# A change to a kernel

A Trainium2 kernel in raw Bass. Each change is traced through the code before it is run; then its result is given, and at the end why.

## The inputs

From the reference program:

~~~python
D_MODEL = 1024
BATCH = 1
SEQ = 256
DEPTH = 2
N_MIXERS = 2
N_CONV_LAYERS = (DEPTH + 1) // 2
N_ATTN_LAYERS = DEPTH // 2
D_FF = 2816
CONV_WIDTH = 31
N_HEADS = 16
HEAD_DIM = D_MODEL // N_HEADS
D_ATTN = N_HEADS * HEAD_DIM
BLOCK_Q = 128
RMS_EPS = 1e-6
LN_EPS = 1e-5
_first_inputs = first_inputs
_narrow_inputs = first_inputs
DEPTH_2 = 1
MLA_HEADS = 8
MLA_NOPE = 128
MLA_ROPE = 64
MLA_V = 128
Q_LORA = 384
KV_LORA = 256
MOBA_HEADS = 8
MOBA_HD = 128
MOBA_BLOCK = 256
MOBA_TOPK = 3
MOBA_QCHUNK = 32
Q_BLOCK = 128
CONV_W = 3
ROPE_THETA = 10000.0
EPS = 1e-6
NEG = -1e30
N_BRANCH = 2
OFF_QLAT = 0
OFF_KVLAT = OFF_QLAT + Q_LORA
OFF_KPE = OFF_KVLAT + KV_LORA
OFF_MOBA = OFF_KPE + MLA_ROPE
OFF_GATE = OFF_MOBA + 3 * MOBA_HEADS * MOBA_HD
IN_COLS = OFF_GATE + N_BRANCH * D_MODEL
F32 = jnp.float32
DEPTH_3 = 1
ATT_HEADS = 8
ATT_HEAD_DIM = 64
ATT_QK_WIDTH = ATT_HEADS * 2 * ATT_HEAD_DIM
ATT_V_WIDTH = ATT_HEADS * 2 * ATT_HEAD_DIM
SSD_EXPAND = 2
SSD_HEAD_DIM = 64
def setup_inputs(seed=0):
    out = dict(first_inputs(seed))
    for name, value in second_inputs(seed + 1).items():
        if name != "x":
            out[name + "_2"] = value
    for name, value in third_inputs(seed + 2).items():
        if name != "x":
            out[name + "_3"] = value
    return out
def setup_inputs(seed=0):
    import zlib
    import numpy as np
    out = dict(_drawn_inputs(seed))
    spreads = {}
    factors = {'attn_norm_2': 8.0,
     'b_gate_2': 8.0,
     'q_norm_2': 8.0,
     'w_uq_2': 8.0,
     'kv_norm_2': 8.0,
     'w_o_mla_2': 2.685,
     'w_o_moba_2': 2.929,
     'ffn_norm_2': 8.0,
     'conv_b_2': 8.0,
     'conv_b_3': 3.359,
     'ssd_norm_w_3': 3.728,
     'lambda_q1_3': 3.079,
     'lambda_k1_3': 3.336,
     'lambda_q2_3': 3.204,
     'lambda_k2_3': 5.418,
     'subln_w_3': 8.0,
     'norm_ffn_w_3': 2.777,
     'b_group_router_3': 5.216,
     'b_expert_router_3': 8.0,
     'final_norm_w_3': 2.75}
    for name, (base, spread) in spreads.items():
        noise = np.random.default_rng([zlib.crc32(name.encode()), seed]).standard_normal(out[name].shape)
        drawn = base * np.exp(spread * noise) if base else spread * noise
        out[name] = jnp.asarray(drawn.astype(out[name].dtype))
    for name, factor in factors.items():
        out[name] = (out[name] * factor).astype(out[name].dtype)
    return out
~~~

## The kernel

This version passes the check below. Parts that the changes do not touch are left out, as marked.

~~~python
from contextlib import ExitStack
import numpy as np
import concourse.bass as bass
from concourse import mybir
P = 128
T = 2
S = T * P
DM = 1024
KC = DM // P
FF = 2816
FC = FF // P
NSLOT = 4
# ... lines 13 to 16 left out
NEXP, HID = 64, 512
SLOTS = 64
# ... lines 19 to 22 left out
ACT, ALU, AX = mybir.ActivationFunctionType, mybir.AluOpType, mybir.AxisListType.X
# ... lines 24 to 56 left out
FIRST = 2 * P
# ... lines 58 to 86 left out
class Chain:
    def __init__(self, eng, sem):
        self.eng, self.sem = eng, sem
# ... lines 90 to 93 left out
    def __call__(self, ins, done=None):
        sem = done if done is not None else self.sem
# ... lines 96 to 124 left out
        self.both = sb("both", [P, 2 * S])
# ... lines 126 to 128 left out
        self.big = sb("big", [P, 24, S])
# ... lines 130 to 132 left out
        self.row = sb("row", [P, N_ROW])
        self.con = sb("con", [P, CONST_ARRAY.shape[1]])
        self.wk = sb("wk", [P, 9216])
        self.ss = sb("ss", [P, 16])
        self.bank = ps("bank", [P, 8, 512])
# ... lines 138 to 154 left out
    def sem(self, name):
        return self.ctx.enter_context(self.nc.semaphore(name))
    def c(self, name):
        a, b = CONST[name]
        return self.con[:, a:b]
# ... lines 160 to 162 left out
    def r(self, name):
        a, b = ROW[name]
        return self.row[:, a:b]
# ... lines 166 to 174 left out
class Stage:
    TOTAL = {}
    UNITS = 0
# ... lines 178 to 198 left out
    def at(self, sem, value):
        return value + self.base[sem.name]
# ... lines 201 to 220 left out
class Setup(Stage):
# ... lines 222 to 229 left out
    def sp(self, sp):
        k = self.k
        sp.dma_start(self.x, k.arg["x"].rearrange("a (t p) n -> p (a t) n", p=P)).then_inc(k.x_loaded, 16)
        sp.dma_start(k.con[:, 0:FIRST], k.arg["constants"][:, 0:FIRST]).then_inc(self.ones_loaded, 16)
    def act(self, act, chain):
        k, nc = self.k, self.k.nc
        act.dma_start(k.par[:, :], k.arg["params"]).then_inc(k.par_loaded, 16)
        for b in range(4):
            act.wait_ge(self.turned, b + 1)
            nc.scalar.activation(k.xT[:, 2 * b:2 * b + 2, :], pair(k.bank[:, 4 + b, :]), ACT.Copy).then_inc(k.x_done, 1)
# ... lines 240 to 271 left out
class Norm(Stage):
# ... lines 273 to 300 left out
    def square(self, act, b):
        act.wait_ge(self.k.x_done, self.x0 + b + 1)
        self.k.nc.scalar.activation(self.sq(b), self.k.xT[:, 2 * b:2 * b + 2, :], ACT.Square).then_inc(self.sq_ready, 1)
# ... lines 304 to 311 left out
    def gather(self, dve, chain, b):
        acc = self.sq(0)
        dve.wait_ge(self.sq_ready, self.at(self.sq_ready, b + 1))
        chain(self.k.nc.vector.tensor_tensor(acc, acc, self.sq(b), ALU.add), self.acc_ready if b == 3 else None)
# ... lines 316 to 350 left out
class FinalThenNorm(Norm):
    TOTAL = {"h_ready": 4, "sq_ready": 8, "acc_ready": 1, "sum_ready": 1, "mean_ready": 1, "root_ready": 1, "rstd_ready": 1}
    def __init__(self, k, name, final, gains, column=False):
        super().__init__(k, name, None, True, column)
        self.final, self.gains = final, gains
# ... lines 356 to 361 left out
    def act(self, act, chain):
        k, nc = self.k, self.k.nc
        for b in range(4):
            act.wait_ge(k.x_done, self.x0 + b + 1)
            nc.scalar.activation(self.sq(b), k.xT[:, 2 * b:2 * b + 2, :], ACT.Square).then_inc(self.sq_ready, 1)
            for c in range(2):
                last = nc.scalar.activation(self.fsq(b)[:, c, :], k.xT[:, 2 * b + c, :], ACT.Square,
                                            scale=k.p(self.final, 2 * b + c))
# ... lines 370 to 372 left out
    def gather(self, dve, chain, b):
        v = self.k.nc.vector
        dve.wait_ge(self.sq_ready, self.at(self.sq_ready, 2 * b + 2))
        chain(v.tensor_tensor(self.sq(0), self.sq(0), self.sq(b), ALU.add))
        chain(v.tensor_tensor(self.fsq(0), self.fsq(0), self.fsq(b), ALU.add), self.acc_ready if b == 3 else None)
    def dve(self, dve, chain):
# ... lines 379 to 381 left out
        second, first = k.both[:, 0:S], k.both[:, S:2 * S]
# ... lines 383 to 388 left out
    def finish(self, dve, chain):
        k, v = self.k, self.k.nc.vector
        second, first = k.both[:, 0:S], k.both[:, S:2 * S]
# ... lines 392 to 402 left out
        for bank, of in ((5, self.fsq(0)), (4, self.sq(0))):
# ... lines 404 to 406 left out
class TokenNorm(Norm):
    TOTAL = {"h_ready": 4, "sq_ready": 4, "acc_ready": 1, "sum_ready": 1, "mean_ready": 1, "root_ready": 1, "rstd_ready": 1}
    def name_sems(self, sem):
        super().name_sems(sem)
        self.turned = sem("turned")
        self.xn_ready = sem("xn_ready")
    def __init__(self, k, name, gain):
        super().__init__(k, name, gain)
        self.route = None
# ... lines 416 to 434 left out
    def act(self, act, chain):
        k, nc = self.k, self.k.nc
        for b in range(4):
            act.wait_ge(k.x_done, self.x0 + b + 1)
            nc.scalar.activation(self.sq(b), k.xT[:, 2 * b:2 * b + 2, :], ACT.Square).then_inc(self.sq_ready, 1)
        act.wait_ge(self.mean_ready, self.at(self.mean_ready, 1))
        nc.scalar.activation(k.ss[:, 4:6], k.ss[:, 2:4], ACT.Sqrt).then_inc(self.root_ready, 1)
        act.wait_ge(self.rstd_ready, self.at(self.rstd_ready, 1))
        act.wait_ge(self.turned, 1)
        for t in range(T):
            for h in range(2):
                last = nc.scalar.activation(k.xn[:, t, :].rearrange("q (a p) -> q p a", a=KC)[:, h * 64:(h + 1) * 64, :],
# ... lines 447 to 459 stand in the diff
        chain(nc.vector.reciprocal(k.ss[:, 6:8], k.ss[:, 4:6]), self.rstd_ready)
class FinalNorm(Stage):
# ... lines 462 to 471 left out
        self.row, self.experts = row, experts
    def quarter(self, ap, n):
        return ap[:, n // 2, (n % 2) * 512:(n % 2 + 1) * 512]
    def act(self, act, chain):
        k, nc = self.k, self.k.nc
        nc.scalar.activation(k.ss[:, 15:16], k.c("ones")[:, 0:1], ACT.Sqrt)
        def root(t):
# ... lines 479 to 486 stand in the diff
        root(1)
    def variance(self, dve, chain, t):
        k, nc = self.k, self.k.nc
        dve.wait_ge(self.squared, self.at(self.squared, 2 * t + 2))
        chain(nc.vector.scalar_tensor_tensor(k.ss[:, 4 + t:5 + t], k.ss[:, 2 * t:2 * t + 1], EPS6, k.ss[:, 2 * t + 1:2 * t + 2],
                                             ALU.add, ALU.add), self.var_ready)
    def inverse(self, dve, chain, t):
        k, nc = self.k, self.k.nc
        dve.wait_ge(self.root_ready, self.at(self.root_ready, t + 1))
        chain(nc.vector.reciprocal(k.ss[:, 10 + t:11 + t], k.ss[:, 8 + t:9 + t]))
# ... lines 497 to 503 stand in the diff
        self.scale(chain, 0)
        self.variance(dve, chain, 1)
        self.scale(chain, 1)
        self.inverse(dve, chain, 1)
        self.scale(chain, 2)
        self.scale(chain, 3)
    def sp(self, sp):
        k = self.k
        out = k.arg["out"].rearrange("a (t p) n -> p (a t) n", p=P)
        for n in range(4):
            sp.wait_ge(self.scaled, n + 1)
            sp.dma_start(self.quarter(out, n), self.quarter(k.x, n)).then_inc(self.stored, 16)
        sp.wait_ge(self.stored, 64)
class GatedUp(Stage):
    UNITS = FC // 2
# ... lines 519 to 527 left out
        self.norm, self.w = norm, w
# ... lines 529 to 540 left out
        norm = self.norm
# ... lines 542 to 573 left out
        norm = self.norm
# ... lines 575 to 585 left out
class SevenUp(GatedUp):
# ... lines 587 to 596 left out
    def quarter(self, j, half, up):
        return self.k.slot(self.slot_of(j), 0, KC, 512)[:, 4 * half:4 * half + 4, up * 256:(up + 1) * 256]
# ... lines 599 to 622 left out
        k, nc, norm = self.k, self.k.nc, self.norm
# ... lines 624 to 663 left out
    def act(self, act, chain):
        nc = self.k.nc
        def take_p1(n):
            self.multiplied(act, n)
            nc.scalar.activation(self.blocks(n, 5, 1), self.product(n, self.P1), ACT.Copy).then_inc(self.p1_taken, 1)
# ... lines 669 to 719 left out
class ConvUp(GatedUp):
    PAD = S + 2
# ... lines 722 to 750 left out
        norm = self.norm
# ... lines 752 to 774 left out
class Project(Stage):
# ... lines 776 to 779 left out
    def __init__(self, k, name, src, chunks, w, scale=1.0, bias=None, by=None, banks=(4, 5, 6, 7), begun=False):
# ... lines 781 to 783 left out
        self.src, self.chunks, self.w, self.scale, self.bias, self.by = src, chunks, w, scale, bias, by
# ... lines 785 to 791 left out
    def one(self, j, c, o):
# ... lines 793 to 795 left out
        return k.nc.tensor.matmul(k.bank[:, self.banks[o // 2], (o % 2) * S:(o % 2 + 1) * S], w[:, c, o * P:(o + 1) * P],
                                  self.src[:, n, :], start=n == 0 and o % 2 == 0, stop=n == self.chunks - 1,
                                  skip_group_check=True)
# ... lines 799 to 803 left out
    def pe(self, pe):
        k, one = self.k, self.one
        end = self.UNITS - 1
# ... lines 807 to 816 left out
        pe.wait_ge(self.loaded(end), self.loads(end))
# ... lines 818 to 825 left out
    def dve(self, dve, chain):
# ... lines 827 to 835 left out
        for b in range(4):
# ... lines 837 to 841 left out
            nc.vector.scalar_tensor_tensor(x, pair(k.bank[:, self.banks[b], :]), self.scale, x, ALU.mult, ALU.add).then_inc(k.x_done, 1)
            self.then.step(dve, chain, b)
class SevenDown(Project):
    UNITS = 6
# ... lines 846 to 851 left out
        super().__init__(k, name, src, FC, w, scale, by=by)
# ... lines 853 to 865 left out
    def quarter(self, j, half, upper):
        return self.k.slot(self.slot_of(j), half * 2048, self.n(j), DM)[:, :, upper * 512:(upper + 1) * 512]
# ... lines 868 to 898 left out
    def pe(self, pe):
        k, end = self.k, self.UNITS - 2
# ... lines 901 to 937 left out
    def act(self, act, chain):
        act.wait_ge(self.out_ready, self.at(self.out_ready, 1))
        self.k.nc.scalar.activation(self.sum(0), self.out(self.P1), ACT.Copy, scale=self.scale).then_inc(self.p1_taken, 1)
# ... lines 941 to 974 left out
class ConvModule(Stage):
    UNITS = 4
# ... lines 977 to 985 left out
        self.norm = norm
# ... lines 987 to 1028 left out
        norm = self.norm
# ... lines 1030 to 1049 left out
        for c, taps, bank in ((6, range(self.TAPS), 4), (7, range(self.TAPS), 5),
                              (5, range(self.TAPS - self.SHARED, self.TAPS), 6)):
# ... lines 1052 to 1071 left out
    def act(self, act, chain):
        k, nc = self.k, self.k.nc
        def diags(a, b):
            for n in range(a, b):
# ... lines 1076 to 1080 left out
                nc.scalar.activation(self.diag(n), k.c("ident"), ACT.Copy,
                                     scale=k.p("conv_w_dw", j * KC + c)).then_inc(self.diag_ready, 1)
# ... lines 1083 to 1109 left out
        for c in range(KC):
            act.wait_ge(self.scaled, c // 2 + 1)
            nc.scalar.activation(k.big[:, c, :], k.big[:, c, :], ACT.Silu,
                                 bias=k.p("conv_ln_b", c), scale=k.p("conv_ln_g", c)).then_inc(self.hid_done, 1)
# ... lines 1114 to 1166 left out
class Heads(Stage):
    G = 8
    UNITS = 8
# ... lines 1170 to 1173 left out
        self.w, self.cols = w, (q0, k0, v0)
        self.norm, self.h = norm, h
# ... lines 1176 to 1188 left out
    def project_qk(self, pe, g, bank=0):
# ... lines 1190 to 1192 left out
        sem, count = self.qk_free(g)
# ... lines 1194 to 1212 left out
        norm = self.norm
# ... lines 1214 to 1233 left out
class Stick(Heads):
# ... lines 1235 to 1251 left out
    def pe(self, pe):
# ... lines 1253 to 1261 left out
        def suffix(g):
# ... lines 1263 to 1266 left out
            for h in range(2):
                nc.tensor.matmul(k.bank[:, 4 + h, 0:S], k.c("gt"), l1[:, h, 0:S], start=True, stop=False,
                                 skip_group_check=True)
# ... lines 1270 to 1465 left out
        for q, cols in ((0, slice(0, P)), (1, slice(P, TRI))):
# ... lines 1467 to 1571 left out
class Latent(Stage):
    UNITS = 2
# ... lines 1574 to 1579 left out
        self.norm = norm
    def name_sems(self, sem):
        self.lat_ready = sem("lat_ready")
        self.taken = sem("taken")
# ... lines 1584 to 1602 left out
    def row(self, base, n=2):
# ... lines 1604 to 1652 left out
    def variance(self, dve, chain):
        k, nc = self.k, self.k.nc
        v, f = nc.vector, self.norm.factor()
        dve.wait_ge(self.sum_ready, self.at(self.sum_ready, 1))
        for n, o in ((self.NQ, 0), (self.NKV, S)):
            var = self.row(self.VAR)[:, o:o + S]
            chain(v.scalar_tensor_tensor(var, k.bank[:, 7, o:o + S], 1.0 / (n * P), f, ALU.mult, ALU.mult))
            chain(v.tensor_tensor(var, var, f, ALU.mult))
            chain(v.tensor_scalar(var, var, EPS6, None, ALU.add), self.var_ready if o else None)
# ... lines 1662 to 1674 left out
class Mla(Softmax):
    UNITS = 4
# ... lines 1677 to 1722 left out
        bank = self.qk_bank(g)
# ... lines 1724 to 1739 left out
    def scores(self, pe, g):
# ... lines 1741 to 1746 left out
        for cols, qs, n in ((slice(0, P), slice(0, P), P), (slice(P, TRI), slice(P, S), S)):
            first = nc.tensor.matmul(k.bank[:, 3, cols], q[:, qs], kn[:, 0:n], start=True, stop=False)
# ... lines 1749 to 1769 left out
class Merge(Stage):
# ... lines 1771 to 1792 left out
        self.guess = None
# ... lines 1794 to 1825 left out
    def first(self, c):
        return self.order.index((c, 0))
    def quarter(self, c, half, second):
        return self.view(self.first(c), second, KC)[:, 4 * half:4 * half + 4, :]
# ... lines 1830 to 1902 left out
    def dve(self, dve, chain):
# ... lines 1904 to 1912 left out
        for c in range(KC):
# ... lines 1914 to 1923 left out
            if self.per == 2:
                dve.wait_ge(k.w_used, self.used(self.order.index((c, 1))))
# ... lines 1926 to 1931 left out
class Angles(Stage):
# ... lines 1933 to 1940 left out
    def sp(self, sp):
        k = self.k
        sp.dma_start(k.con[:, FIRST:], k.arg["constants"][:, FIRST:]).then_inc(k.con_loaded, 16)
        sp.dma_start(k.row[:, :], k.arg["rows"].to_broadcast([P, N_ROW])).then_inc(k.row_loaded, 16)
# ... lines 1945 to 1987 left out
        self.norm = norm
# ... lines 1989 to 1991 left out
class SubNorm(Stage):
    KIND, TOTAL = "Rms", dict.fromkeys(("squared", "sum_ready", "var_ready", "root_ready"), 1)
    COLS = 8400
# ... lines 1995 to 2040 left out
    def variance(self, dve, chain):
        k, nc = self.k, self.k.nc
        dve.wait_ge(self.sum_ready, self.at(self.sum_ready, 1))
        chain(nc.vector.tensor_scalar(self.columns(0), k.bank[:, 5, 0:2 * self.HEADS], 1.0 / P, EPS5, ALU.mult, ALU.add),
              self.var_ready)
        chain(nc.vector.tensor_scalar(k.ss[:, 14:15], k.p("subln_w_3", 0), 0.8, None, ALU.mult))
# ... lines 2047 to 2049 left out
    def apply(self, dve, b):
# ... lines 2051 to 2053 left out
        nc.vector.scalar_tensor_tensor(x, x, k.ss[:, 14:15], pair(k.bank[:, 5, :]), ALU.mult, ALU.mult).then_inc(self.applied, 1)
class StepSizes(Stage):
    UNITS = 1
# ... lines 2057 to 2068 left out
        self.norm = norm
# ... lines 2070 to 2097 left out
    def row(self, h):
# ... lines 2099 to 2108 left out
        chain(nc.scalar.activation(self.scratch(128, 64), self.scratch(64, 64), ACT.Exp, scale=-1.0))
        chain(nc.scalar.activation(self.scratch(128, 64), self.scratch(128, 64), ACT.Ln, bias=1.0), self.log_ready)
# ... lines 2111 to 2132 left out
class Ssd(Stage):
    G, R, D = 8, 4, 64
    UNITS = 16
# ... lines 2136 to 2140 left out
    PAD, CV, SV, SEG, XT, XDT, XW, CB, ZS, TMP, Y = 0, 1036, 2060, 3084, 4108, 4620, 5132, 5388, 5772, 6284, 7308
# ... lines 2142 to 2258 left out
    def act(self, act, chain):
        k, nc = self.k, self.k.nc
        pad = self.w4(self.PAD, 4 * self.PADW).rearrange("p (a n) -> p a n", a=4)
        def copy_in(g):
# ... lines 2263 to 2265 left out
            for b in range(2):
                nc.scalar.activation(pad[:, 2 * b:2 * b + 2, 3:], k.bank[:, b, :].rearrange("p (a n) -> p a n", a=2),
                                     ACT.Copy).then_inc(self.copied, 1)
# ... lines 2269 to 2278 left out
        def take_yt(g):
            act.wait_ge(self.yt_ready, g + 1)
            for ch in range(2):
                last = nc.scalar.activation(k.big[:, 2 * g + ch, :], k.bank[:, 4, ch * S:(ch + 1) * S], ACT.Copy,
                                            scale=k.p("ssd_norm_w_3", 2 * g + ch))
            last.then_inc(self.yt_taken, 1)
        def load_rows(g):
            for r in range(self.R):
                act.dma_start(self.rows(g, r), self.dt.row(4 * g + r).to_broadcast([P, S])).then_inc(self.rows_loaded[g % 2], 16)
# ... lines 2288 to 2346 left out
        def per_head(cols, g, t=T):
# ... lines 2348 to 2402 left out
class Guess:
    LOGITS, SCR, FIRST, SECOND, BOTH, NEITHER, COLS, SUMS, IDS = 0, 72, 136, 200, 264, 328, 392, 400, 408
# ... lines 2405 to 2409 left out
    def at(self, a, n):
        return self.k.guess[:, a:a + n]
# ... lines 2412 to 2434 left out
    def dve(self, chain):
        k, v = self.k, self.k.nc.vector
        logits, scr, ids = self.at(self.LOGITS, 72), self.at(self.SCR, 64), self.at(self.IDS, 2)
        groups, experts = logits[:, 0:8], logits[:, 8:72]
# ... lines 2439 to 2455 left out
        both = self.at(self.BOTH, 64)
# ... lines 2457 to 2459 left out
class Route(Stage):
    UNITS = 1
# ... lines 2462 to 2464 left out
        self.norm, self.experts = norm, None
    def name_sems(self, sem):
        self.oh_ready = sem("oh_ready")
        self.list_ready = sem("list_ready")
        self.rank_ready = sem("rank_ready")
        self.dest_ready = sem("dest_ready")
        self.row_ready = sem("row_ready")
        self.exp_in = sem("exp_in")
        self.exp_out = sem("exp_out")
        self.rows_taken = sem("rows_taken")
        self.eid_ready = sem("eid_ready")
# ... lines 2476 to 2492 left out
    def pe(self, pe):
        k, nc = self.k, self.k.nc
        pe.wait_ge(self.oh_ready, 1)
        for t in range(T):
            last = nc.tensor.matmul(k.bank[:, 7, 0:64], k.c("ones"), k.oh[:, 2, t, :], start=t == 0, stop=t == 1)
# ... lines 2498 to 2507 stand in the diff
        pe.wait_ge(self.experts.xs_taken, KC)
        for b, src in ((5, k.dest), (6, k.wgt)):
# ... lines 2510 to 2512 left out
        last.then_inc(self.row_ready, 1)
    def act(self, act, chain):
        k, nc = self.k, self.k.nc
        act.wait_ge(self.exp_in, 1)
# ... lines 2517 to 2522 stand in the diff
    def dve(self, dve, chain):
        k, nc = self.k, self.k.nc
        v = nc.vector
        sm, wk = k.small, k.wk
        def tt(out, a, b, op, done=None):
            chain(v.tensor_tensor(out, a, b, op), done)
        def cols(a, n):
            return sm[:, a:a + n]
# ... lines 2531 to 2559 left out
        first_max(el, 64, cols(6, 2), k.oh[:, 0, :, :], scr)
        chain(v.scalar_tensor_tensor(el, k.oh[:, 0, :, :], -3e30, el, ALU.mult, ALU.add))
        first_max(el, 64, cols(8, 2), k.oh[:, 1, :, :], scr)
        tt(k.oh[:, 2, :, :], k.oh[:, 0, :, :], k.oh[:, 1, :, :], ALU.add, self.oh_ready)
# ... lines 2564 to 2586 stand in the diff
        slots = wk[:, 800:928].rearrange("p (t n) -> p t n", t=T)
        ranks = k.drow[:, 0:128].rearrange("p (t n) -> p t n", t=T)
        tokens, counts = wk[:, 528:592], k.drow[:, 128:192]
        chain.mark(v.tensor_copy(ranks, rank))
        chain(v.tensor_copy(counts, cnt))
        chain(v.tensor_tensor_scan(tokens, counts, zero, 0.0, ALU.add, ALU.add))
        tt(tokens, tokens, counts, ALU.subtract)
        tt(slots, every(tokens), ranks, ALU.add)
        for c in range(2):
# ... lines 2596 to 2601 stand in the diff
        tt(first, big, end, ALU.mult)
        chain(v.tensor_reduce(cols(3, 1), first, AX, ALU.max))
# ... lines 2604 to 2620 stand in the diff
        tt(shift, base, both, ALU.mult)
        chain(v.scalar_tensor_tensor(shift, second, float(SLOTS), shift, ALU.mult, ALU.subtract))
        tt(slots, every(base), ranks, ALU.add)
        chain(v.scalar_tensor_tensor(scr, ranks, SLOTS - 0.5, every(shift), ALU.is_lt, ALU.mult))
# ... lines 2625 to 2634 left out
        dve.wait_ge(self.row_ready, 2)
        chain(v.tensor_copy(k.first[0:1, 2:P], k.bank[0:1, 4, 2 * P:3 * P - 2]), self.eid_ready)
class Experts(Stage):
    PIECES = 3
    fence = False
    def name_sems(self, sem):
        self.sel_ready = sem("sel_ready")
        self.xs_made = sem("xs_made")
        self.xs_taken = sem("xs_taken")
        self.xg_ready = sem("xg_ready")
        self.silu_ready = sem("silu_ready")
        self.hid_ready = sem("hid_ready")
        self.ht_ready = sem("ht_ready")
        self.ht_taken = sem("ht_taken")
# ... lines 2649 to 2655 stand in the diff
    WIDE = 2 * S + SLOTS
    XS, XG, Y, SI, HI, HT, GW, TM, G = 1024, 5632, 6144, 6656, 7168, 7424, 7680, 7936, 8192
    GATE, UP, TURN, DOWN = 7, 4, (4, 6), 5
    def __init__(self, k, name, route):
        super().__init__(k, name)
        self.route = route
        self.guess = Guess(k)
        self.half_loaded = k.sem("half_loaded")
    def at_block(self, i, per, h, c):
        per2 = 2 * per
        return per * h + (c - per) if i is None else i * per2 + (per * (h + 1) + c)
# ... lines 2667 to 2671 left out
    def arrived(self, eng, i, h, n):
        sem, count = self.landing(self.SLOT[3 * h + n])
        eng.wait_ge(sem, count + 16 * h if i is None else i * 16 + (count + 16 * (h + 1)))
    def freed(self, i, h, n):
        return self.at_block(i, 3, h, self.u0 + NSLOT + n)
    def w(self, base, n):
        return self.k.wk[:, base:base + n]
# ... lines 2679 to 2684 left out
    def sorted_rows(self):
        return self.w(self.XS, KC * self.WIDE).rearrange("p (c n) -> p c n", c=KC)
    def window(self):
        return self.w(self.XG, KC * SLOTS).rearrange("p (c n) -> p c n", c=KC)
    def load(self, sp, e, i, h, guessed=False):
# ... lines 2690 to 2698 left out
            sp.dma_start(to if n < 2 else to.rearrange("p (m n) -> p m n", m=2), w).then_inc(self.landing(self.SLOT[3 * h + n])[0], 16)
    def sp(self, sp):
        k = self.k
# ... lines 2702 to 2720 stand in the diff
        pe.wait_ge(self.sel_ready, 1)
        for c in range(KC):
            if c >= 3:
                pe.wait_ge(self.xs_taken, c - 2)
            for t in range(T):
                last = nc.tensor.matmul(k.bank[:, 5 + c % 3, :], k.xn[:, t, c * P:(c + 1) * P], self.w(self.G + t * 512, 512),
                                        start=t == 0, stop=t == 1)
            last.then_inc(self.xs_made, 1)
    def take_sorted(self, act):
        k, nc = self.k, self.k.nc
        for c in range(KC):
            act.wait_ge(self.xs_made, c + 1)
            nc.scalar.activation(self.sorted_rows()[:, c, 0:2 * S], k.bank[:, 5 + c % 3, :], ACT.Copy,
                                 scale=k.p("norm_ffn_w_3 by row", c)).then_inc(self.xs_taken, 1)
    def put(self, pe, final=False):
        k, nc = self.k, self.k.nc
        gw, y = self.w(self.GW, S), self.w(self.Y, 512)
        for n in range(4):
            r = slice((n % 2) * SLOTS, (n % 2 + 1) * SLOTS)
            last = nc.tensor.matmul(k.bank[:, n, :], gw[r, (n // 2) * P:(n // 2 + 1) * P], y[r, :], start=False, stop=True,
                                    skip_group_check=True)
            if final:
                last.then_inc(self.put_done, 1)
# ... lines 2744 to 2758 stand in the diff
        ident = k.c("ident")
        xg, hid, ht = self.w(self.XG, KC * SLOTS), self.w(self.HI, 256), self.w(self.HT, 256)
        pe.wait_ge(self.xg_ready, self.at_block(i, 1, h, 1))
        for j, bank in enumerate((self.GATE, self.UP)):
            self.arrived(pe, i, h, j)
            for c in range(KC):
                for m in range(2):
                    last = nc.tensor.matmul(k.bank[m * SLOTS:(m + 1) * SLOTS, bank, 0:256], xg[:, c * SLOTS:(c + 1) * SLOTS],
                                            self.piece(h, j)[:, c * 512 + m * 256:c * 512 + (m + 1) * 256],
# ... lines 2768 to 2776 stand in the diff
            r = slice((c // 2) * SLOTS, (c // 2 + 1) * SLOTS)
            last = nc.tensor.transpose(k.bank[:, self.TURN[c // 2], (c % 2) * SLOTS:(c % 2 + 1) * SLOTS], hid[r, (c % 2) * P:(c % 2 + 1) * P],
                                       ident[r, r])
        last.then_inc(self.ht_ready, 1)
        pe.wait_ge(self.ht_taken, self.at_block(i, 1, h, 1))
        self.arrived(pe, i, h, 2)
        for c in range(4):
            for m in range(2):
                a = c * DM + m * 512
# ... lines 2786 to 2814 stand in the diff
        for t in range(T):
            g = self.w(self.G + t * 512, 512)
            chain(v.tensor_scalar(g, k.c("iota"), k.pslot[:, t:t + 1], None, ALU.is_equal))
            chain(v.scalar_tensor_tensor(g, k.c("iota"), k.pslot[:, 2 + t:3 + t], g, ALU.is_equal, ALU.add),
                  self.sel_ready if t else None)
    def dve(self, dve, chain):
# ... lines 2821 to 2829 stand in the diff
            by_row = self.w(self.HI, 256).rearrange("q (a p) -> q p a", a=2)
            up, gate = (ap.rearrange("q (p a) -> q p a", a=2) for ap in (k.bank[:, self.UP, 0:256], self.w(self.SI, 256)))
            chain(v.tensor_tensor(by_row, up, gate, ALU.mult), self.hid_ready)
            if i is not None:
                dve.wait_ge(self.put_done, self.at_block(i, 1, h, 0))
# ... lines 2835 to 2839 left out
        dve.wait_ge(self.route.rows_taken, 2)
        block(None, 1)
        n = self.rounds(dve)
        with dve.Fori(0, n) as i:
            chain.enter(i, 6, [(self.hid_ready, 2), (self.gw_ready, 2)])
# ... lines 2845 to 2856 stand in the diff
        norm = Norm(k, f"n{i}{n}", ("norm_g", g * KC))
        up = norm.up = SevenUp(k, f"up{i}{n}", norm, a["ffn_w_in"][i, n])
# ... lines 2859 to 2863 left out
        norm = Norm(k, f"n{i}b", ("norm_g", (3 * i + 1) * KC), scaled=i == 0, column=i == 1)
# ... lines 2865 to 2877 left out
    a, big, mt = k.arg, k.big, merged(k)
    w_in = a["w_in_2"][0]
    norm = FinalThenNorm(k, "n2a", "final_g", 0)
# ... lines 2881 to 2887 left out
    norm = Norm(k, "n2b", ("ffn_norm_2", 0))
# ... lines 2889 to 2891 left out
def third_block(k):
    a, big, mt = k.arg, k.big, merged(k)
    w_in = a["w_in_3"][0]
    cos, sin = k.ang[:, 0:S], k.ang[:, S:2 * S]
    norm = FinalThenNorm(k, "n3a", "final_norm_2", KC, column=True)
# ... lines 2897 to 2904 left out
    route = plan[-1].route = Route(k, "route", plan[-1])
    experts = route.experts = Experts(k, "moe", route)
    merge.guess = experts.guess
    experts.final = FinalNorm(k, "f3", "final_norm_w_3", experts)
# ... lines 2909 to 2911 left out
def build(nc, arg, only=None):
# ... lines 2913 to 2917 left out
        k.oh = k.sb("oh", [P, 3, T, NEXP])
        k.dest, k.wgt = k.sb("dest", [P, 4]), k.sb("wgt", [P, 4])
        k.drow, k.wrow = k.sb("drow", [P, 2 * S]), k.sb("wrow", [P, 2 * S])
        k.eid, k.rounds, k.first = k.sb("eid", [P, P], I32), k.sb("rounds", [P, 4], I32), k.sb("first", [P, P], I32)
        k.small, k.pslot = k.sb("small", [P, 40]), k.sb("pslot", [P, 8])
        k.ext, k.guess, k.gid = k.sb("ext", [P, SLOT]), k.sb("guess", [P, 416]), k.sb("gid", [P, 2], I32)
        k.ext_loaded = k.sem("ext_loaded")
        plan = (only or stages)(k)
        for stage, norm in zip(plan, plan[1:]):
# ... lines 2927 to 2929 left out
        def run(eng, kind, chain=None):
# ... lines 2931 to 2975 left out
~~~

## The check

Each version is built for the chip and then run in the instruction-level simulator with its race detector on. The run must end, and the outputs must be finite and agree with the reference within bounds. A version can fail by a data race, a semaphore race, a deadlock, NaN or inf, wrong values, a read of memory that it has not written, or a refusal by the build. The simulator fills memory that was never written with NaN and refuses most reads of bytes that still belong to an earlier tile. The race detector takes semaphore waits and drains, with what follows from them, as order. Queue order serves between TensorE's matmuls and transposes, except in the row-tile case below; on another engine it does not order a compute instruction's write after an earlier compute instruction's read, whatever the distance. It also counts as data races, when nothing orders them, two engines on one PSUM bank and 32-partition quadrant, reads included; two matmuls from different row tiles of one tiling mode into one bank and quadrant; and two Pool instructions in which different Q7 cores both read or both write the same 16 partitions, the cores being counted from each operand's start partition. A wait on an engine's compute instruction covers its earlier compute instructions. Most reads of SBUF or PSUM bytes last written under another tensor's name are refused, padding included.

## Change 1, to the kernel above

~~~diff
--- before.py
+++ after.py
@@ -447,13 +447,9 @@
                                             k.bank[:, 2 * t + h, :].rearrange("q (p a) -> q p a", a=KC), ACT.Copy,
                                             scale=k.ss[:, 6 + t:7 + t])
         last.then_inc(self.xn_ready, 1)
-        for t in range(T):
-            last = nc.scalar.activation(k.x[:, t, :].rearrange("p (a n) -> p a n", a=2), k.bank[:, 2 * t:2 * t + 2, :], ACT.Copy)
-        last.then_inc(self.xn_ready, 1)
     def dve(self, dve, chain):
         k, nc = self.k, self.k.nc
         self.gather(dve, chain, 3)
-        self.route.experts.empty(chain)
         dve.wait_ge(self.sum_ready, self.at(self.sum_ready, 1))
         chain(nc.vector.tensor_scalar(k.ss[:, 2:4], k.bank[:, 4, 0:2], 1.0 / DM, EPS6, ALU.mult, ALU.add), self.mean_ready)
         dve.wait_ge(self.root_ready, self.at(self.root_ready, 1))
@@ -479,8 +475,8 @@
             act.wait_ge(self.var_ready, self.at(self.var_ready, t + 1))
             nc.scalar.activation(k.ss[:, 8 + t:9 + t], k.ss[:, 4 + t:5 + t], ACT.Sqrt).then_inc(self.root_ready, 1)
         for n in range(4):
-            act.wait_ge(self.experts.x_summed, n + 1)
-            nc.scalar.activation(k.wk[:, n * 512:(n + 1) * 512], self.quarter(k.x, n), ACT.Square, scale=1.0 / 32,
+            act.wait_ge(self.experts.put_done, self.experts.taken * 2 + (n + 1))
+            nc.scalar.activation(k.wk[:, n * 512:(n + 1) * 512], k.bank[:, n, :], ACT.Square, scale=1.0 / 32,
                                  accum_out=k.ss[:, n:n + 1]).then_inc(self.squared, 1)
             if n == 2:
                 root(0)
@@ -497,7 +493,7 @@
     def scale(self, chain, n):
         k, nc = self.k, self.k.nc
         x = self.quarter(k.x, n)
-        chain(nc.vector.scalar_tensor_tensor(x, x, k.ss[:, 10 + n // 2:11 + n // 2], k.r(self.row)[:, (n % 2) * 512:(n % 2 + 1) * 512],
+        chain(nc.vector.scalar_tensor_tensor(x, k.bank[:, n, :], k.ss[:, 10 + n // 2:11 + n // 2], k.r(self.row)[:, (n % 2) * 512:(n % 2 + 1) * 512],
                                              ALU.mult, ALU.mult), self.scaled)
     def dve(self, dve, chain):
         self.inverse(dve, chain, 0)
@@ -2498,10 +2494,9 @@
         nc.tensor.matmul(k.bank[:, 6, 0:128], k.c("lt"), k.oh[:, 2, :, :], start=True, stop=False, skip_group_check=True)
         last = nc.tensor.matmul(k.bank[:, 6, 64:128], k.c("ones"), k.oh[:, 2, 0, :], start=False, stop=True, skip_group_check=True)
         last.then_inc(self.rank_ready, 1)
+        self.experts.gather(pe)
         pe.wait_ge(self.list_ready, 1)
         nc.tensor.transpose(k.bank[0:1, 4, P:2 * P], k.small[:, 0:1], k.c("ident")).then_inc(self.row_ready, 1)
-        self.experts.clear(pe)
-        self.experts.gather(pe)
         pe.wait_ge(self.list_ready, 2)
         nc.tensor.transpose(k.bank[0:1, 4, 2 * P:3 * P], k.small[:, 2:3], k.c("ident")).then_inc(self.row_ready, 1)
         pe.wait_ge(self.dest_ready, 1)
@@ -2517,6 +2512,8 @@
         chain(nc.scalar.activation(k.wk[:, 300:316], k.wk[:, 300:316], ACT.Exp))
         chain(nc.scalar.activation(k.small[:, 20:22], k.small[:, 20:22], ACT.Exp), self.exp_out)
         self.experts.take_sorted(act)
+        act.wait_ge(self.eid_ready, 1)
+        self.experts.take_window(act, slice(0, 1)).then_inc(self.experts.xg_ready, 1)
         act.wait_ge(self.row_ready, 3)
         chain(nc.scalar.activation(k.drow[:, :], k.bank[:, 5, :], ACT.Copy), self.rows_taken)
         chain(nc.scalar.activation(k.wrow[:, :], k.bank[:, 6, :], ACT.Copy), self.rows_taken)
@@ -2564,23 +2561,10 @@
         tt(cols(20, 2), cols(8, 2), cols(6, 2), ALU.subtract, self.exp_in)
         dve.wait_ge(self.rank_ready, 1)
         cnt = k.bank[:, 7, 0:64]
-        nb, end, big = wk[:, 600:664], wk[:, 664:728], wk[:, 728:792]
         zero = wk[:, 928:992]
         chain.mark(v.memset(zero, 0.0))
         guess = self.experts.guess
         both, second = guess.at(guess.BOTH, 64), guess.at(guess.SECOND, 64)
-        chain(v.scalar_tensor_tensor(nb, cnt, 0.5, guess.at(guess.NEITHER, 64), ALU.is_gt, ALU.mult))
-        for n in range(1, S // SLOTS):
-            chain(v.scalar_tensor_tensor(nb, cnt, n * SLOTS + 0.5, nb, ALU.is_gt, ALU.add))
-        chain(v.tensor_tensor_scan(end, nb, zero, 0.0, ALU.add, ALU.add))
-        chain(v.tensor_scalar(big, end, k.c("row"), None, ALU.is_le))
-        chain(v.tensor_reduce(cols(1, 1), big, AX, ALU.add))
-        chain(v.tensor_scalar(cols(0, 1), cols(1, 1), float(NEXP - 1), None, ALU.min), self.list_ready)
-        chain(v.tensor_copy(k.rounds[0:1, 0:1], end[0:1, NEXP - 1:NEXP]))
-        chain(v.tensor_single_scalar(k.rounds[0:1, 1:2], k.rounds[0:1, 0:1], 1, ALU.logical_shift_right))
-        chain(v.tensor_single_scalar(k.rounds[0:1, 2:3], k.rounds[0:1, 1:2], 1, ALU.add))
-        dve.wait_ge(self.row_ready, 1)
-        chain(v.tensor_copy(k.eid[0:1, :], k.bank[0:1, 4, P:2 * P]), self.eid_ready)
         def every(row):
             return row.rearrange("p (t n) -> p t n", t=1).to_broadcast([P, T, NEXP])
         rank = k.bank[:, 6, 0:128].rearrange("p (t n) -> p t n", t=T)
@@ -2596,6 +2580,24 @@
             tt(scr, slots, k.oh[:, c, :, :], ALU.mult)
             chain(v.tensor_reduce(k.pslot[:, 2 * c:2 * c + 2], scr, AX, ALU.add))
         self.experts.select(chain)
+        of = wk[:, 464:528]
+        for n, oh in enumerate((guess.at(guess.FIRST, 64), second)):
+            tt(of, tokens, oh, ALU.mult)
+            chain(v.tensor_reduce(cols(14 + n, 1), of, AX, ALU.add))
+        chain(v.tensor_copy(k.first[0:1, 0:2], cols(14, 2)[0:1, :]), self.eid_ready)
+        nb, end, big = wk[:, 600:664], wk[:, 664:728], wk[:, 728:792]
+        chain(v.scalar_tensor_tensor(nb, cnt, 0.5, guess.at(guess.NEITHER, 64), ALU.is_gt, ALU.mult))
+        for n in range(1, S // SLOTS):
+            chain(v.scalar_tensor_tensor(nb, cnt, n * SLOTS + 0.5, nb, ALU.is_gt, ALU.add))
+        chain(v.tensor_tensor_scan(end, nb, zero, 0.0, ALU.add, ALU.add))
+        chain(v.tensor_scalar(big, end, k.c("row"), None, ALU.is_le))
+        chain(v.tensor_reduce(cols(1, 1), big, AX, ALU.add))
+        chain(v.tensor_scalar(cols(0, 1), cols(1, 1), float(NEXP - 1), None, ALU.min), self.list_ready)
+        chain(v.tensor_copy(k.rounds[0:1, 0:1], end[0:1, NEXP - 1:NEXP]))
+        chain(v.tensor_single_scalar(k.rounds[0:1, 1:2], k.rounds[0:1, 0:1], 1, ALU.logical_shift_right))
+        chain(v.tensor_single_scalar(k.rounds[0:1, 2:3], k.rounds[0:1, 1:2], 1, ALU.add))
+        dve.wait_ge(self.row_ready, 1)
+        chain(v.tensor_copy(k.eid[0:1, :], k.bank[0:1, 4, P:2 * P]), self.eid_ready)
         first = wk[:, 400:464]
         tt(first, big, counts, ALU.mult)
         chain(v.tensor_reduce(cols(2, 1), first, AX, ALU.add))
@@ -2604,17 +2606,12 @@
         tt(cols(3, 1), k.c("row"), cols(3, 1), ALU.subtract)
         chain(v.scalar_tensor_tensor(cols(2, 1), cols(3, 1), float(SLOTS), cols(2, 1), ALU.mult, ALU.add))
         tt(nb, end, nb, ALU.subtract)
-        of = wk[:, 464:528]
         chain(v.tensor_scalar(of, nb, k.c("row"), None, ALU.is_le))
         tt(of, of, big, ALU.subtract)
         tt(of, of, both, ALU.mult)
         chain(v.tensor_reduce(cols(3, 1), of, AX, ALU.add))
         chain(v.scalar_tensor_tensor(cols(2, 1), cols(3, 1), float(SLOTS), cols(2, 1), ALU.mult, ALU.add))
         chain(v.tensor_scalar(cols(2, 1), cols(2, 1), float(2 * S), None, ALU.min), self.list_ready)
-        for n, oh in enumerate((guess.at(guess.FIRST, 64), second)):
-            tt(of, tokens, oh, ALU.mult)
-            chain(v.tensor_reduce(cols(14 + n, 1), of, AX, ALU.add))
-        chain(v.tensor_copy(k.first[0:1, 0:2], cols(14, 2)[0:1, :]))
         base, shift = wk[:, 200:264], wk[:, 320:384]
         tt(base, nb, both, ALU.subtract)
         chain(v.tensor_scalar(base, base, float(SLOTS), 2.0 * SLOTS, ALU.mult, ALU.add))
@@ -2649,7 +2646,6 @@
         self.y_taken = sem("y_taken")
         self.gw_ready = sem("gw_ready")
         self.put_done = sem("put_done")
-        self.x_summed = sem("x_summed")
         self.tail_chain = sem("tail_chain")
     def rounds(self, eng, less=0):
         return eng.value_load(self.k.rounds[0:1, 2 - less:3 - less], min_val=1, max_val=NBLK // 2)
@@ -2702,19 +2698,11 @@
         sp.wait_ge(self.guess.ready, 1)
         for h in (1, 0):
             self.load(sp, sp.value_load(k.gid[0:1, 1 - h:2 - h], min_val=0, max_val=NEXP - 1), None, h, guessed=True)
-        sp.wait_ge(self.route.eid_ready, 1)
+        sp.wait_ge(self.route.eid_ready, 2)
         self.load(sp, sp.value_load(k.eid[0:1, 0:1], min_val=0, max_val=NEXP - 1), None, 1)
         with sp.Fori(0, self.rounds(sp, 1)) as i:
             for h in range(2):
                 self.load(sp, sp.value_load(k.eid[0:1, bass.ds(i * 2 + (1 + h), 1)], min_val=0, max_val=NEXP - 1), i, h)
-    def clear(self, pe):
-        k, nc = self.k, self.k.nc
-        pe.wait_ge(self.route.norm.xn_ready, 2)
-        pe.wait_ge(self.y_taken, 1)
-        pe.wait_ge(self.gw_ready, 1)
-        for n in range(4):
-            nc.tensor.matmul(k.bank[:, n, :], self.w(self.GW, P), self.w(self.Y, 512), start=True, stop=True,
-                             skip_group_check=True)
     def gather(self, pe):
         k, nc = self.k, self.k.nc
         pe.wait_ge(self.route.norm.xn_ready, 1)
@@ -2744,15 +2732,14 @@
         if not final:
             last.then_inc(self.put_done, 1)
     def pe(self, pe):
-        pe.wait_ge(self.route.rows_taken, 2)
-        pe.wait_ge(self.route.eid_ready, 2)
         self.block(pe, None, 1)
+        pe.wait_ge(self.route.eid_ready, 3)
         n = self.rounds(pe)
         with pe.Fori(0, n) as i:
             for h in range(2):
                 self.block(pe, i, h)
-        pe.wait_ge(self.y_taken, n * 2 + 2)
-        pe.wait_ge(self.gw_ready, n * 2 + 2)
+        pe.wait_ge(self.y_taken, n * 2 + 1)
+        pe.wait_ge(self.gw_ready, n * 2 + 1)
         self.put(pe, final=True)
     def block(self, pe, i, h):
         k, nc = self.k, self.k.nc
@@ -2768,9 +2755,11 @@
                                             start=c == 0, stop=c == KC - 1)
             last.then_inc(k.w_used, 1)
         if i is not None:
-            pe.wait_ge(self.y_taken, self.at_block(i, 1, h, 1))
-            pe.wait_ge(self.gw_ready, self.at_block(i, 1, h, 1))
+            pe.wait_ge(self.y_taken, self.at_block(i, 1, h, 0))
+            pe.wait_ge(self.gw_ready, self.at_block(i, 1, h, 0))
             self.put(pe)
+        if i is None:
+            pe.wait_ge(self.route.rows_taken, 2)
         pe.wait_ge(self.sel_ready, 1)
         pe.wait_ge(self.hid_ready, self.at_block(i, 1, h, 1))
         for c in range(4):
@@ -2786,29 +2775,26 @@
                 last = nc.tensor.matmul(k.bank[m * SLOTS:(m + 1) * SLOTS, self.DOWN, :], ht[:, c * SLOTS:(c + 1) * SLOTS],
                                         self.piece(h, 2)[:, a:a + 512], start=c == 0, stop=c == 3)
         last.then_inc(k.w_used, 1)
+    def take_window(self, act, index):
+        first = act.value_load(self.k.first[0:1, index], min_val=0, max_val=2 * S)
+        return self.k.nc.scalar.activation(self.window(), self.sorted_rows()[:, :, bass.ds(first, SLOTS)], ACT.Copy)
     def act(self, act, chain):
         k, nc = self.k, self.k.nc
-        def take_window(index):
-            first = act.value_load(k.first[0:1, index], min_val=0, max_val=2 * S)
-            return nc.scalar.activation(self.window(), self.sorted_rows()[:, :, bass.ds(first, SLOTS)], ACT.Copy)
         def block(i, h):
             act.wait_ge(k.w_used, self.freed(i, h, 1))
             nc.scalar.activation(self.w(self.SI, 256), k.bank[:, self.GATE, 0:256], ACT.Silu).then_inc(self.silu_ready, 1)
             act.wait_ge(k.w_used, self.freed(i, h, 2))
-            take_window(slice(1, 2) if i is None else bass.ds(i * 2 + (h + 2), 1)).then_inc(self.xg_ready, 1)
+            self.take_window(act, slice(1, 2) if i is None else bass.ds(i * 2 + (h + 2), 1)).then_inc(self.xg_ready, 1)
             act.wait_ge(self.ht_ready, self.at_block(i, 1, h, 1))
             nc.scalar.activation(pair(self.w(self.HT, 256)), k.bank[:, self.TURN[0]:self.TURN[1] + 1:2, 0:P], ACT.Copy).then_inc(self.ht_taken, 1)
             act.wait_ge(k.w_used, self.freed(i, h, 3))
             nc.scalar.activation(self.w(self.Y, 512), k.bank[:, self.DOWN, :], ACT.Copy).then_inc(self.y_taken, 1)
-        act.wait_ge(self.route.eid_ready, 2)
-        take_window(slice(0, 1)).then_inc(self.xg_ready, 1)
+        act.wait_ge(self.route.eid_ready, 3)
         block(None, 1)
-        with act.Fori(0, self.rounds(act)) as i:
+        n = self.taken = self.rounds(act)
+        with act.Fori(0, n) as i:
             for h in range(2):
                 block(i, h)
-    def empty(self, chain):
-        chain(self.k.nc.vector.memset(self.w(self.Y, 512), 0.0), self.y_taken)
-        chain(self.k.nc.vector.memset(self.w(self.GW, S), 0.0), self.gw_ready)
     def select(self, chain):
         k, v = self.k, self.k.nc.vector
         chain.mark(v.memset(self.sorted_rows()[:, :, 2 * S:], 0.0))
@@ -2821,9 +2807,6 @@
         k, nc = self.k, self.k.nc
         v = nc.vector
         part, gw, tm = k.pslot[:, 4:5], self.w(self.GW, S), self.w(self.TM, S)
-        def quarter(n):
-            x = k.x[:, n // 2, (n % 2) * 512:(n % 2 + 1) * 512]
-            return v.tensor_tensor(x, k.bank[:, n, :], x, ALU.add)
         def block(i, h):
             dve.wait_ge(self.silu_ready, self.at_block(i, 1, h, 1))
             dve.wait_ge(k.w_used, self.freed(i, h, 2))
@@ -2845,12 +2828,8 @@
             for h in range(2):
                 block(i, h)
         chain.leave(n)
-        for j in range(4):
-            dve.wait_ge(self.put_done, n * 2 + (j + 1))
-            quarter(j).then_inc(self.x_summed, 1)
-            if j == 2:
-                chain.sem = self.tail_chain
-                self.final.variance(dve, chain, 0)
+        chain.sem = self.tail_chain
+        self.final.variance(dve, chain, 0)
 def first_block(k):
     a, big, plan = k.arg, k.big, []
     def ffn(i, n, g):
~~~

### Trace

1. The hunks in order.
 - TokenNorm.act: drops the copy of banks 0-3 into `k.x` and the second `xn_ready`. TokenNorm.dve: drops `experts.empty` (memsets of Y and GW, one `y_taken`, one `gw_ready`).
 - FinalNorm.act: waits on `put_done` at `taken * 2 + n + 1` and squares `k.bank[:, n, :]`. `scale` reads that bank too.
 - Route.pe: `gather` (banks 5-7) moves ahead of the `list_ready` wait and the bank 4 transpose; `clear` (banks 0-3) goes.
 - Route.act: after `take_sorted`, waits `eid_ready` 1 and takes the first window.
 - Route.dve: the `nb`/`end`/`big`/`eid` block moves from before the rank copies to after `select`; the `first[0:2]` copy moves ahead of it and gains `eid_ready`.
 - Experts: `x_summed` goes; `eid_ready` thresholds become 2 (SP), 3 (PE, ACT); `rows_taken` wait moves into `block`; `y_taken`/`gw_ready` thresholds fall by one; `take_window` becomes a method; `empty`, `clear` and the final `quarter` adds go.

2. `eid_ready`. DVE increments it at `first[0:1, 0:2]` (1), at the `eid` copy (2), at `first[0:1, 2:P]` (3). SP loads `eid` after 2; ACT takes the first window after 1; ACT's `block(None, 1)` reads `first[1]` and rounds after 3; PE loads rounds after 3. `rounds` is written before the `eid` copy, so 3 covers it. The counts agree.

3. `y_taken` and `gw_ready`. With `empty` gone, ACT's `block(None)` gives `y_taken` 1. For trip i=0, h=0, `at_block(0, 1, 0, 0)` = 0 + 1 = 1; h=1 asks 2; i=1, h=0 asks 3. Each is the count after the preceding block. The last wait, `n * 2 + 1`, equals 1 + 2n. `chain.enter(i, 6, [(self.hid_ready, 2), (self.gw_ready, 2)])` still has two `gw_ready` per trip. The DVE wait on `put_done` at `at_block(i, 1, h, 0)` is 1 for the first trip, the first put, as before. The counts close.

4. FinalNorm's wait. `put` with `final=True` increments per bank, after 2n loop puts, so bank n is finished at `taken * 2 + n + 1`. `self.taken` is set in Experts.act from ACT's own load, ahead of FinalNorm.act on that engine if stages run in plan order. No fault shows here.

5. Does `put`, with `start=False`, add onto x in banks 0-3? Previously `clear` set the written bits over whole banks with `start=True` zeros. Now the bits are those that the TokenNorm transposes left. The Trainium skill's PSUM page states that a first-flag matmul clears the bits of its whole bank and quadrants, after which unflagged matmuls overwrite where bits are clear. The transposes' flags are in lines left out, so this can lose parts of x, but the printed lines do not decide it.

6. The moved `gather`. It waits `xn_ready` 1 and `sel_ready` 1. For c = 0, 1, 2 there is no other wait, as `if c >= 3` guards `xs_taken`. It writes `k.bank[:, 5 + c % 3, :]`: c=0 bank 5, c=1 bank 6, c=2 bank 7, each all 512 columns on 128 partitions; c=3 returns to bank 5 after `xs_taken` 1, c=5 to bank 7 after `xs_taken` 3, and c=7 is the last, in bank 6. Who still reads those banks on DVE once `sel_ready` is given?

7. Bank 6: `rank = k.bank[:, 6, 0:128]` is copied by `chain.mark(v.tensor_copy(ranks, rank))` before `select`, and later uses name `ranks`. Since `sel_ready` is attached to a later DVE instruction, and a wait covers earlier ones, that read is done. Bank 6 closes.

8. Bank 7: `cnt = k.bank[:, 7, 0:64]`. The copy `chain(v.tensor_copy(counts, cnt))` also precedes `select`. But the moved block still names `cnt`: `chain(v.scalar_tensor_tensor(nb, cnt, 0.5, guess.at(guess.NEITHER, 64), ALU.is_gt, ALU.mult))`, then for n = 1, 2, 3 (S // SLOTS = 4) `chain(v.scalar_tensor_tensor(nb, cnt, n * SLOTS + 0.5, nb, ALU.is_gt, ALU.add))`. These four reads of bank 7 columns 0:64 now follow `select`, which has already incremented `sel_ready`.

9. Could any wait hold PE's c=2 write back until those four reads finish? PE's waits from `sel_ready` to c=2 are none. `list_ready` 1, which comes after the four reads, is waited for only after the whole `gather`. Before the change, DVE's `list_ready` for this block preceded PE's gather, and `sel_ready` also followed the `nb` reads. Now neither order exists. Could DVE's reads be held until PE has passed? DVE waits for no gather semaphore there either. So PE writes bank 7 and DVE reads it with nothing between them.

10. Timing does not help. DVE runs six chained operations after `sel_ready` (two multiplies, two reductions, the copy to `first`, then the first `nb`), while PE needs only four matmuls for c=0, 1 to reach bank 7. The counts would then be overwritten with gathered activations, so `nb`, `end` and the expert list could be wrong as well. ACT's `take_sorted` reading bank 7 for c=2 beside DVE's `cnt` is a second unordered pair; the Trainium skill's PSUM page counts even two engines' reads of one bank and quadrant as a collision.

11. The early window on ACT. `take_sorted` writes `sorted_rows()[:, c, 0:2 * S]`, the last with c=7; `take_window` reads all eight chunks directly afterwards. Previously `act.wait_ge(self.row_ready, 3)` stood between, and PE gave that after `xs_taken` KC, so the writes were known complete. Now the only wait is `eid_ready` 1, from DVE, which never waited on `xs_taken`. The Trainium skill's VectorE page reports stale same-engine reads with no semaphore, including ScalarE's accumulator result used as the next operation's scale. Whether `value_load` supplies a drain is not printed, so this is a further probable race.

12. Weighing. The bank 7 conflict is present on every schedule: four DVE reads of `cnt` against the unguarded c=2 matmul, in the same bank and all quadrants, with no ordering semaphore. It is met before the experts run and before any output can be compared. The ACT read after write is a second candidate of the same kind, and the written bits of banks 0-3 a later wrong-value risk. The forecast is that the race detector reports a data race in PSUM bank 7.

Verdict before the run: it fails with a data race (chance of passing: 3 in 100).

### Result

The version failed with a data race.

~~~text
PsumBankConflict: PSUM bank conflict (core 0): DVE READ(bank) and the earlier PE WRITE(bank) both use PSUM bank 7, partitions 0-31, and nothing orders them: the earlier instruction is PE instruction #7459 and engine DVE is only synchronized with PE instructions through #7453.
Prior Instruction I-9152 :  PE Matmult out=[dt.float32@bank_set+3584:[[4096, 128], [1, 512]]] in=[dt.float32@wk_set+8704:[[9216, 128], [1, 512]], dt.float32@big_set+1280:[[6144, 128], [1, 128]]] start_tensor_calc=False stop_tensor_calc=True tile_size=(128, 128) tile_position=(0, 0)  update:S[Experts_xs_made]++1
Current Instruction I-15989 : DVE TensorScalarPtr wait:S[Route_eid_ready]>=1 out=[dt.float32@wk_set+600:[[9216, 128], [1, 64]]] in=[dt.float32@bank_set+3584:[[4096, 128], [1, 64]], 0.5, dt.float32@guess_set+328:[[416, 128], [1, 64]]] op0=AluOpType.is_gt reverse0=False op1=AluOpType.mult reverse1=False apply_transpose=False is_tensor_scalar_addr=False is_scalar_tensor_tensor=True is_tensor_tensor_scan=False negate_second_output=False  update:S[dve_chain]++1
~~~

## Trying a fix

Steps 8 to 10: #7459 is gather's c=2, t=1 matmul, and I-15989 is the first moved `cnt` read. The repair needs the SBUF copy `counts`. Step 11's ACT read needs `xs_taken`; block(None)'s bank 4 matmuls also precede `eid_ready` 3, which covers DVE's last read there.

~~~diff
--- before.py
+++ after.py
@@ -2513,4 +2513,5 @@
         chain(nc.scalar.activation(k.small[:, 20:22], k.small[:, 20:22], ACT.Exp), self.exp_out)
         self.experts.take_sorted(act)
+        act.wait_ge(self.experts.xs_taken, KC)
         act.wait_ge(self.eid_ready, 1)
         self.experts.take_window(act, slice(0, 1)).then_inc(self.experts.xg_ready, 1)
@@ -2587,7 +2588,7 @@
         chain(v.tensor_copy(k.first[0:1, 0:2], cols(14, 2)[0:1, :]), self.eid_ready)
         nb, end, big = wk[:, 600:664], wk[:, 664:728], wk[:, 728:792]
-        chain(v.scalar_tensor_tensor(nb, cnt, 0.5, guess.at(guess.NEITHER, 64), ALU.is_gt, ALU.mult))
+        chain(v.scalar_tensor_tensor(nb, counts, 0.5, guess.at(guess.NEITHER, 64), ALU.is_gt, ALU.mult))
         for n in range(1, S // SLOTS):
-            chain(v.scalar_tensor_tensor(nb, cnt, n * SLOTS + 0.5, nb, ALU.is_gt, ALU.add))
+            chain(v.scalar_tensor_tensor(nb, counts, n * SLOTS + 0.5, nb, ALU.is_gt, ALU.add))
         chain(v.tensor_tensor_scan(end, nb, zero, 0.0, ALU.add, ALU.add))
         chain(v.tensor_scalar(big, end, k.c("row"), None, ALU.is_le))
@@ -2749,4 +2750,6 @@
         for j, bank in enumerate((self.GATE, self.UP)):
             self.arrived(pe, i, h, j)
+            if i is None and j == 1:
+                pe.wait_ge(self.route.eid_ready, 3)
             for c in range(KC):
                 for m in range(2):
~~~

DVE reads bank 7 only before `sel_ready`, and `counts` survives in `k.drow` until ACT's copy after `row_ready` 3. The added waits count increments that already exist and close no cycle: DVE's third `eid_ready` needs only Route's transposes. The main remaining risk is step 5: left-out transposes may leave written bits in banks 0-3 clear, so that `put` would overwrite x. That could still give wrong values. Chance of passing: 66 in 100.

The patched version gave wrong values.

~~~text
output 0 (1, 256, 1024): relative error 7.727e-01 (under 2e-2 is asked for); farthest at (0, 146, 728): -5.7080278396606445 for 5.779861927032471
~~~

### A second try, on top of the first

The first try's cause was right: the bank 7 race is gone, and a fault that it hid now shows, the one that step 5 left open. Element (0, 146, 728) lies in bank 3, column 216. The removed `clear` wrote zeros with `start=True` over all 512 columns of banks 0-3, so every bit was set and each `put` added; x stood apart in `k.x`. The change makes x in PSUM the seed, but `put` uses `start=False`: it overwrites x wherever the bit is clear. Likely the left-out transposes, which fill a bank in parts, clear each other's bits. This repair supplies x with every bit set. An identity matmul with `start=True` from `k.x` does so, which needs the removed copy and second `xn_ready` back.

~~~diff
--- before.py
+++ after.py
@@ -448,4 +448,7 @@
                                             scale=k.ss[:, 6 + t:7 + t])
         last.then_inc(self.xn_ready, 1)
+        for t in range(T):
+            last = nc.scalar.activation(k.x[:, t, :].rearrange("p (a n) -> p a n", a=2), k.bank[:, 2 * t:2 * t + 2, :], ACT.Copy)
+        last.then_inc(self.xn_ready, 1)
     def dve(self, dve, chain):
         k, nc = self.k, self.k.nc
@@ -2496,4 +2499,5 @@
         last.then_inc(self.rank_ready, 1)
         self.experts.gather(pe)
+        self.experts.seed(pe)
         pe.wait_ge(self.list_ready, 1)
         nc.tensor.transpose(k.bank[0:1, 4, P:2 * P], k.small[:, 0:1], k.c("ident")).then_inc(self.row_ready, 1)
@@ -2705,4 +2709,10 @@
             for h in range(2):
                 self.load(sp, sp.value_load(k.eid[0:1, bass.ds(i * 2 + (1 + h), 1)], min_val=0, max_val=NEXP - 1), i, h)
+    def seed(self, pe):
+        k, nc = self.k, self.k.nc
+        pe.wait_ge(self.route.norm.xn_ready, 2)
+        for n in range(4):
+            nc.tensor.matmul(k.bank[:, n, :], k.c("ident"), k.x[:, n // 2, (n % 2) * 512:(n % 2 + 1) * 512], start=True, stop=True,
+                             skip_group_check=True)
     def gather(self, pe):
         k, nc = self.k, self.k.nc
~~~

Each seed matmul covers a whole bank, so x stands there with all bits set and every `put` adds to it. FinalNorm still reads PSUM; `empty` and the final adds stay gone. The seed waits for ACT's second `xn_ready`, after its last reads of banks 0-3, and DVE rewrites `k.x` only behind `put_done`, so no race or deadlock is expected. The risk is that the wrong values have another source in left-out lines. Chance of passing: 80 in 100.

The patched version passed the check.

The passing run confirms that `start=True` seeds of x cure the second fault; no run tested the `xs_taken` or bank 4 wait alone, and the patched version was not run on a chip. It gives up dropping the `k.x` copy, and four seed matmuls stand in place of the four of `clear`. The seeds supply x and the written bits together, so the run does not by itself show that clear bits were the fault; that the transposes clear them is a guess at left-out lines. The second try's "its last reads of banks 0-3" are only TokenNorm's, as FinalNorm's ACT reads those banks later. The first try's "DVE's last read there" is only Route's, as DVE's expert blocks read bank 4 again. Its "needs only Route's transposes" is too strong: `gather`, with its `xs_taken` waits on ACT, stands ahead of those transposes in the PE queue.

## Why change 1 failed

The rule for the race is in the check's text: two engines on one bank and quadrant need an order. In the passing kernel the `nb` reads came before `sel_ready`, and `gather` stood after the `list_ready` 1 wait.

The second fault falls under the rule of step 5: an unflagged matmul adds where the bit is set and overwrites where it is clear.

A chip is exposed too: on trn2 such a pair raises a collision error and colliding reads mostly return wrong data, and a late read would take gathered activations for counts.

The trace in hindsight. The forecast of a data race in bank 7 was right. Steps 6 to 9 decided it, and the c=2 pair is the message's own.

Step 5's risk fits what followed: with the race gone the values were wrong, and seeding banks 0-3 with x by flagged matmuls made the check pass. That the transposes left the bits clear rests on left-out lines.

Step 11's second race is supported but was not run alone; the patched version adds `act.wait_ge(self.experts.xs_taken, KC)`.

Step 2 closed `eid_ready` on counts alone and missed a likely further race, not run alone: no wait printed ahead of PE's UP matmuls in `block(None, 1)`, which write bank 4, is shown to follow DVE's copy into `k.first[0:1, 2:P]` from bank 4. The patched version puts `pe.wait_ge(self.route.eid_ready, 3)` before them.

To carry over. When a PE block is moved ahead of a wait, or a read of a PSUM bank is moved behind a semaphore, list every other engine's reads and writes of each bank and quadrant that the block writes, and find for each the wait that puts it before or after the block. When a matmul with `start=True` is removed, find what now sets or clears the written bits for the unflagged matmuls that follow.
